# A change to a kernel

A Trainium2 kernel in raw Bass. Each change is traced through the code before it is run; then its result is given, and at the end why.

## The inputs

From the reference program:

~~~python
D_MODEL = 1024
BATCH = 1
SEQ = 512
DEPTH = 2
RMS_EPS = 1e-6
NEG_INF = -1e30
Q_BLOCK = 128
GLA_HEADS = 4
GLA_DK = 64
GLA_DV = 128
GLA_GATE_RANK = 16
GLA_TAU = 16.0
GLA_CHUNK = 64
DSA_HEADS = 4
DSA_HEAD_DIM = 64
IDX_HEADS = 8
IDX_DIM = 32
DSA_TOPK = 256
MLA_HEADS = 4
MLA_Q_RANK = 192
MLA_KV_RANK = 128
MLA_NOPE_DIM = 64
MLA_ROPE_DIM = 32
MLA_V_DIM = 64
MLA_QK_DIM = MLA_NOPE_DIM + MLA_ROPE_DIM
ROPE_THETA = 10000.0
D_FF = 4 * D_MODEL
GLA_WIDTH = GLA_HEADS * GLA_DV
DSA_WIDTH = DSA_HEADS * DSA_HEAD_DIM
MLA_WIDTH = MLA_HEADS * MLA_V_DIM
D_MIX = GLA_WIDTH + DSA_WIDTH + MLA_WIDTH
IN_SPLITS = (
    GLA_HEADS * GLA_DK,
    GLA_HEADS * GLA_DK,
    GLA_WIDTH,
    GLA_WIDTH,
    GLA_GATE_RANK,
    DSA_WIDTH,
    DSA_WIDTH,
    DSA_WIDTH,
    IDX_HEADS * IDX_DIM,
    IDX_DIM,
    IDX_HEADS,
    MLA_Q_RANK,
    MLA_KV_RANK,
    MLA_ROPE_DIM,
)
D_IN = sum(IN_SPLITS)
kernel_name = "hybrid_gla_dsa_mla_parallel_heads"
def setup_inputs(seed: int = 0) -> dict:
    key = jax.random.key(seed)
    ks = jax.random.split(key, 24)
    f32 = jnp.float32
    def dense(k, shape, fan_in, scale=1.0):
        return jax.random.normal(k, shape, f32) * (scale * fan_in ** -0.5)
    def gain(k, shape):
        return 1.0 + 0.02 * jax.random.normal(k, shape, f32)
    res_scale = (2 * DEPTH) ** -0.5
    return {
        "x": jax.random.normal(ks[0], (BATCH, SEQ, D_MODEL), f32),
        "attn_norm": gain(ks[1], (DEPTH, D_MODEL)),
        "w_in": dense(ks[2], (DEPTH, D_MODEL, D_IN), D_MODEL),
        "gla_gate_up": dense(ks[3], (DEPTH, GLA_GATE_RANK, GLA_HEADS * GLA_DK), GLA_GATE_RANK),
        "gla_gate_bias": 0.1 * jax.random.normal(ks[4], (DEPTH, GLA_HEADS * GLA_DK), f32),
        "gla_out_norm": gain(ks[5], (DEPTH, GLA_HEADS, GLA_DV)),
        "dsa_q_norm": gain(ks[6], (DEPTH, DSA_HEAD_DIM)),
        "dsa_k_norm": gain(ks[7], (DEPTH, DSA_HEAD_DIM)),
        "dsa_out_norm": gain(ks[8], (DEPTH, DSA_HEADS, DSA_HEAD_DIM)),
        "mla_q_latent_norm": gain(ks[9], (DEPTH, MLA_Q_RANK)),
        "mla_kv_latent_norm": gain(ks[10], (DEPTH, MLA_KV_RANK)),
        "mla_w_uq": dense(ks[11], (DEPTH, MLA_Q_RANK, MLA_HEADS * MLA_QK_DIM), MLA_Q_RANK),
        "mla_w_ukv": dense(ks[12], (DEPTH, MLA_KV_RANK, MLA_HEADS * (MLA_NOPE_DIM + MLA_V_DIM)), MLA_KV_RANK),
        "mla_q_norm": gain(ks[13], (DEPTH, MLA_QK_DIM)),
        "mla_k_norm": gain(ks[14], (DEPTH, MLA_QK_DIM)),
        "mla_out_norm": gain(ks[15], (DEPTH, MLA_HEADS, MLA_V_DIM)),
        "w_out": dense(ks[16], (DEPTH, D_MIX, D_MODEL), D_MIX, res_scale),
        "mlp_norm": gain(ks[17], (DEPTH, D_MODEL)),
        "w_up": dense(ks[18], (DEPTH, D_MODEL, D_FF), D_MODEL),
        "w_down": dense(ks[19], (DEPTH, D_FF, D_MODEL), D_FF, res_scale),
    }
def setup_inputs(seed=0):
    import zlib
    import numpy as np
    out = dict(_drawn_inputs(seed))
    spreads = {}
    factors = {'gla_gate_bias': 3.843,
     'gla_out_norm': 6.698,
     'dsa_q_norm': 6.673,
     'dsa_k_norm': 6.726,
     'dsa_out_norm': 6.32,
     'mla_q_latent_norm': 7.266,
     'mla_kv_latent_norm': 4.711,
     'mla_q_norm': 6.879,
     'mla_k_norm': 7.346,
     'mla_out_norm': 5.911,
     'mlp_norm': 3.119}
    for name, (base, spread) in spreads.items():
        noise = np.random.default_rng([zlib.crc32(name.encode()), seed]).standard_normal(out[name].shape)
        drawn = base * np.exp(spread * noise) if base else spread * noise
        out[name] = __import__('jax').numpy.asarray(drawn.astype(out[name].dtype))
    for name, factor in factors.items():
        out[name] = (out[name] * factor).astype(out[name].dtype)
    return out
~~~

## The kernel

This version passes the check below. Parts that the changes do not touch are left out, as marked.

~~~python
from contextlib import ExitStack
import numpy as np
import concourse.bass as bass
from concourse import mybir
F32 = mybir.dt.float32
F32R = mybir.dt.float32r
ALU = mybir.AluOpType
ACT = mybir.ActivationFunctionType
P = 128
T = 512
D = 1024
KB = D // P
TB = T // P
# ... lines 14 to 18 left out
GLA_H, GLA_DK, GLA_DV, RANK, TAU, CHUNK = 4, 64, 128, 16, 16.0, 64
H, DH = 4, 64
IDX_H, IDX_D = 8, 32
MIXED = [0, 1, 2, 3, 6, 7, 4, 5]
TOPK = min(256, T // 4)
SEL_AT = {1: 0, 2: 2 * P, 3: 5 * P, 4: 9 * P}
Q_RANK, KV_RANK, NOPE, ROPE = 192, 128, 64, 32
QK = NOPE + ROPE
NCHUNK = T // CHUNK
# ... lines 28 to 30 left out
UNITS = ["iq0", "iq1", "small", "dv", "dv", "dv", "cq", "ckv", "dq0", "dq1", "dk0", "dk1",
         "gq0", "gq1", "gk0", "gk1", "gg0", "gg1", "gg2", "gg3", "gv", "gv", "gv", "gv"]
N_IN = len(UNITS)
# ... lines 34 to 48 left out
C_BLK = C_ID + P
# ... lines 50 to 61 left out
    def at(self, layer, k):
        return self.sem, layer * self.per + (self.start + k + 1)
N_ATT = 2 * H * TB
LEAD, LAG, PLANES = 3, 2, 4
PAIR = 2 * TB
# ... lines 67 to 69 left out
TURNING = ["gs0"] + [f"lg{j}" for j in range(LEAD)]
for _j in range(N_ATT):
    TURNING += [f"lg{_j + LEAD}"] if _j + LEAD < N_ATT else []
    TURNING += [f"gs{SCORE_SLOT[_j]}"] if _j in SCORE_SLOT else []
    TURNING += [f"gst{STAT_SLOT[_j]}"] if _j in STAT_SLOT else []
USES = (
    [("iq0", 0), ("xstat", 6), ("iq1", 1), ("rcol", 7), ("small", 0),
     ("dv0", 4), ("dv1", 5), ("dv2", 6), ("dv3", 7), ("cq", 1), ("glr", 6)]
    + [(f"rel{i}", 2 + i % 2) for i in range(3 * IDX_H)]
    + [("ckv", 0), ("gz0", 4), ("gz1", 5), ("dq0", 1), ("cqst", 6), ("ckvst", 7)]
    + [("dq1", 0), ("dqst0", 2), ("mq0", 4), ("dk0", 1), ("mqst0", 6), ("mrot0", 7)]
    + [("dqst1", 3), ("mq1", 5), ("dk1", 0), ("mqst1", 6), ("mrot1", 7), ("dkst0", 2), ("mq2", 4)]
    + [("gq0", 1), ("mqst2", 6), ("mrot2", 7), ("dkst1", 3), ("mq3", 5)]
    + [("gq1", 0), ("mqst3", 6), ("mrot3", 7), ("krot", 2), ("mk0", 4)]
    + [("gk0", 1), ("mkst0", 6), ("mk1", 5), ("gk1", 0), ("mkst1", 7), ("mk2", 4)]
# ... lines 85 to 92 stand in the diff
    + [(f"aost{b}", 7) for b in range(2 * H // 2)]
    + [(f"out{d}", 4 + d % 2) for d in range(KB)] + [("mstat", 6)]
)
NO_FILL = ("ao0", "ao1", "ao2", "ao3")
class Banks:
    def __init__(self, ctx, nc):
        self.place, self.per, self.fills = {}, [0] * 8, [0] * 8
# ... lines 100 to 108 left out
    def filled(self, l, name):
        b, _, k = self.place[name]
        return self.fill[b], l * self.fills[b] + (k + 1)
    def vacant(self, l, name):
        b, k, _ = self.place[name]
        return self.free[b], l * self.per[b] + (k + 1)
    def freed(self, l, name):
        b, k, _ = self.place[name]
        return self.free[b], l * self.per[b] + (k + 2)
    def on_fill(self, name):
        return self.fill[self.place[name][0]], 1
    def on_read(self, name):
        return self.free[self.place[name][0]], 1
# ... lines 122 to 127 left out
def build_trunk(nc, x_in, stream, params, consts, out):
    with ExitStack() as ctx:
# ... lines 130 to 143 left out
        xgh, xh0 = place("xgh", [P, KB, T], F32R)
        xgl, xl0 = place("xgl", [P, KB, T], F32R)
        raw, _ = place("raw", [P, 2, 1024])
        wh, _ = place("wh", [P, 2, 1024], F32R)
        wl, _ = place("wl", [P, 2, 1024], F32R)
        gqp, g0 = place("gqp", [P, GLA_H, T])
        kinv, _ = place("kinv", [P, 2, T])
        ke, ke0 = place("ke", [P, 2, TB, 256])
        gvt, _ = place("gvt", [P, TB, GLA_H * GLA_DV])
        e1, _ = place("e1", [P, 2, T])
# ... lines 154 to 166 left out
        st, _ = place("st", [P, NCHUNK, 2, GLA_DV], at=a0)
# ... lines 168 to 187 left out
        rcol, _ = place("rcol", [P, TB])
# ... lines 189 to 196 left out
        blk = con[:, C_BLK:C_BLK + P]
# ... lines 198 to 207 left out
        B = Banks(ctx, nc)
# ... lines 209 to 226 left out
        zeroed = S("zeroed", 6)
# ... lines 228 to 247 left out
        mix_ready = S("mix_ready", KB)
# ... lines 249 to 285 left out
        def _(pool):
# ... lines 287 to 301 left out
            with pool.Fori(0, DEPTH) as l:
                pool.wait_ge(*x_ready.at(l, -1))
                alone(pool)
                pool.memset(ikp[:], 0.0).then_inc(zeroed.sem, 1)
                pool.memset(dqp[:], 0.0).then_inc(zeroed.sem, 1)
                pool.memset(gqp[:], 0.0).then_inc(zeroed.sem, 1)
                pool.wait_ge(*lo_ready.at(l, POOL_LOW[0] + AHEAD - 1))
                for u in POOL_LOW:
# ... lines 310 to 312 left out
                    if u == 7:
                        pool.wait_ge(*B.filled(l, "rel23"))
                        alone(pool)
                        pool.memset(sct[:], 0.0).then_inc(zeroed.sem, 1)
                    if u == 19:
                        pool.wait_ge(*B.filled(l, "mv1"))
                        alone(pool)
                    if u in (19, 21):
                        pool.memset(ke[:, (u - 19) // 2], 0.0).then_inc(zeroed.sem, 1)
# ... lines 322 to 325 left out
                def add_share(g, d):
                    pool.wait_ge(dn_freed[d % 2].sem, l * 16 + g * 4 + (d // 2 + 2))
                    pool.tensor_tensor(x[:, d], x[:, d], rsb[:, d % 2], ALU.add).then_inc(x_ready.sem, 1)
# ... lines 329 to 337 left out
        def _(pe):
            def weights_ready(l, u):
                pe.wait_ge(*lo_ready.at(l, u))
            def n_block(k):
                return slice(k * P, (k + 1) * P)
            def feature_unit(l, u, name, act_h, act_l, order=range(KB), before=None):
                s = u % 2
                weights_ready(l, u)
                pe.wait_ge(*B.vacant(l, name))
                bank = B[name]
                order = list(order)
                for n, k in enumerate(order):
                    if before is not None:
                        before(k)
                    wk_h, wk_l = wh[:, s, n_block(k)], wl[:, s, n_block(k)]
                    last = n == len(order) - 1
                    pe.matmul(bank[:], wk_l, act_h[:, k], start=(n == 0), stop=False)
                    pe.matmul(bank[:], wk_h, act_h[:, k], start=False, stop=False)
                    m = pe.matmul(bank[:], wk_h, act_l[:, k], start=False, stop=last)
                m.then_inc(*B.on_fill(name))
            def token_units(l, u0, blocks, width, stem):
                for i, (ka, kb) in enumerate(blocks):
# ... lines 360 to 362 left out
                    for tb in range(TB):
                        bank = B[f"{stem}{tb}"]
                        if i == 0:
                            pe.wait_ge(*B.vacant(l, f"{stem}{tb}"))
                        for k in range(ka, kb):
# ... lines 368 to 371 left out
                            last = k == KB - 1
# ... lines 373 to 375 left out
                        if i == len(blocks) - 1 and tb < TB - 1:
                            m.then_inc(*B.on_fill(f"{stem}{tb}"))
                    if i == len(blocks) - 1:
                        m.then_inc(*B.on_fill(f"{stem}{TB - 1}"))
                    else:
                        m.then_inc(token_spent.sem, 1)
            def stat(l, name, lhsT, rhs, rows=P):
                pe.wait_ge(*nsq_ready.at(l, norm_index(name)))
                pe.wait_ge(*B.vacant(l, name))
                pe.matmul(B[name][0:rows, :], lhsT, rhs, start=True, stop=True).then_inc(*B.on_fill(name))
            def sq_of(name):
                return sqb[:, norm_index(name) % 2]
            pe.wait_ge(*ones_ready.at(0, 0))
            with pe.Fori(0, DEPTH) as l:
# ... lines 390 to 393 left out
                def total(name, half):
                    pe.wait_ge(*sq_summed.at(l, half * KB + KB - 1))
                    pe.wait_ge(*B.vacant(l, name))
                    pe.matmul(B[name][:], ones[:], lnb[:], start=True, stop=True).then_inc(*B.on_fill(name))
                def mla_q(h):
                    name = f"mq{h}"
                    pe.wait_ge(*nrs_used.at(l, 0))
                    pe.wait_ge(*B.vacant(l, name))
# ... lines 402 to 404 left out
                    pe.matmul(B[name][0:QK], par[0:64, c:c + QK], cqn[0:64, 1], start=False, stop=True)\
                        .then_inc(*B.on_fill(name))
                def mla_q_rest(h):
                    stat(l, f"mqst{h}", ones[0:QK, 0:QK], sq_of(f"mqst{h}")[0:QK], QK)
                    pe.wait_ge(*qg_ready.at(l, h))
                    pe.wait_ge(*B.vacant(l, f"mrot{h}"))
                    alone(pe)
                    pe.matmul(B[f"mrot{h}"][64:QK], con[64:QK, C_ROT:C_ROT + ROPE], tf[64:QK, h % 2],
                              start=True, stop=True).then_inc(*B.on_fill(f"mrot{h}"))
                def mla_k(h):
                    name = f"mk{h}"
                    pe.wait_ge(*nrs_used.at(l, 1))
                    pe.wait_ge(*B.vacant(l, name))
                    c = W_UKV + h * (NOPE + DH)
                    pe.matmul(B[name][0:NOPE], par[:, c:c + NOPE], ckvn[:], start=True, stop=True)\
                        .then_inc(*B.on_fill(name))
                def mla_k_stat(h):
# ... lines 422 to 424 left out
                    pe.wait_ge(*B.vacant(l, name))
                    pe.matmul(B[name][0:QK], ones[0:NOPE, 0:QK], sq_of(name)[0:NOPE], start=True, stop=False)
                    pe.matmul(B[name][0:QK], ones[64:QK, 0:QK], cqn[64:QK, 1], start=False, stop=True)\
                        .then_inc(*B.on_fill(name))
                def mla_v(i):
                    name = f"mv{i}"
                    pe.wait_ge(*B.vacant(l, name))
# ... lines 432 to 436 left out
                    m.then_inc(*B.on_fill(name))
# ... lines 438 to 445 left out
                pe.wait_ge(*B.vacant(l, "rcol"))
                for tb in range(TB):
                    m = pe.transpose(B["rcol"][:, tb * P:(tb + 1) * P], rb[:, tb * P:(tb + 1) * P], ident)
                m.then_inc(*B.on_fill("rcol"))
# ... lines 450 to 454 left out
                pe.wait_ge(*B.vacant(l, "glr"))
# ... lines 456 to 458 left out
                m.then_inc(*B.on_fill("glr"))
                pe.wait_ge(*B.freed(l, "iq1"))
                pe.wait_ge(*ik_ready.at(l, 3))
                for i, (qb, h) in enumerate(REL):
                    pe.wait_ge(*B.vacant(l, f"rel{i}"))
                    n = (qb + 1) * P
                    pe.matmul(B[f"rel{i}"][:, 0:n], iqT[:, h // 4, qb * P:(qb + 1) * P], ikp[:, h % 4, 0:n],
                              start=True, stop=True).then_inc(*B.on_fill(f"rel{i}"))
                unit(7)
                pe.wait_ge(*B.freed(l, "glr"))
                for pr in range(2):
                    pe.wait_ge(*B.vacant(l, f"gz{pr}"))
                    pe.matmul(B[f"gz{pr}"][:], par[0:RANK, W_GATE + pr * P:W_GATE + (pr + 1) * P], glrs[:],
                              start=True, stop=True).then_inc(*B.on_fill(f"gz{pr}"))
                unit(8)
                pe.wait_ge(*nsq_ready.at(l, 0))
                pe.wait_ge(*B.vacant(l, "cqst"))
                pe.matmul(B["cqst"][:], ones[:], sqb[:, 0], start=True, stop=False)
                pe.matmul(B["cqst"][:], ones[0:64, :], lnb[0:64], start=False, stop=True)\
                    .then_inc(*B.on_fill("cqst"))
# ... lines 479 to 497 left out
                pe.wait_ge(*B.vacant(l, "krot"))
                alone(pe)
                pe.matmul(B["krot"][64:QK], con[64:QK, C_ROT:C_ROT + ROPE], kT[64:QK, 2],
                          start=True, stop=True).then_inc(*B.on_fill("krot"))
# ... lines 502 to 514 left out
                unit(18)
                mla_v(1)
                for pr in range(2):
                    pe.wait_ge(*kend_ready.at(l, pr))
                    pe.wait_ge(*B.vacant(l, f"ketr{pr}"))
                    for tb in range(TB):
                        m = pe.transpose(B[f"ketr{pr}"][:, tb * P:(tb + 1) * P],
                                         tf[:, pr, tb * P:(tb + 1) * P], ident)
# ... lines 523 to 542 stand in the diff
                    pe.wait_ge(*B.vacant(l, f"gs{h}"))
                    for tb in range(TB):
                        tk = slice(tb * P, (tb + 1) * P)
                        m = pe.matmul(B[f"gs{h}"][:, tk], kinv[:, h // 2, tk], gqp[:, h, tk], start=True, stop=True)
                    m.then_inc(*B.on_fill(f"gs{h}"))
                def gla_out(h):
                    name = f"go{h}"
                    pe.wait_ge(*B.vacant(l, name))
# ... lines 551 to 553 left out
                    for tb in range(TB):
                        pe.matmul(B[name][:, tb * P:(tb + 1) * P], gvt[:, tb, h * GLA_DV:(h + 1) * GLA_DV],
                                  sct[:, h % 2, tb], start=True, stop=False)
                        for c in (2 * tb, 2 * tb + 1):
                            if c == 0:
                                continue
                            m = pe.matmul(B[name][:, c * CHUNK:(c + 1) * CHUNK], st[:, c, h // 2],
                                          gqp[:, h, c * CHUNK:(c + 1) * CHUNK], start=False,
                                          stop=(c % 2 == 1))
                    m.then_inc(*B.on_fill(name))
                def logits(j):
                    i = j % (H * TB)
                    h, qb = divmod(i, TB)
                    name = f"lg{j}"
                    n = (qb + 1) * P
                    pe.wait_ge(*B.vacant(l, name))
                    if j < H * TB:
# ... lines 571 to 573 left out
                    pe.matmul(B[name][:, 0:n], lhs, rhs, start=True, stop=True).then_inc(*B.on_fill(name))
                def turn(j):
                    name = f"pt{j}"
                    pe.wait_ge(*B.vacant(l, name))
                    pe.wait_ge(*pn_ready.at(l, j))
                    for kb in range(j % TB + 1):
                        m = pe.transpose(B[name][:, kb * P:(kb + 1) * P],
                                         probs(j)[:, kb * P:(kb + 1) * P], ident)
                    m.then_inc(*B.on_fill(name))
                def weigh(j):
                    h, qb = divmod(j % (H * TB), TB)
                    name = f"ao{j // PAIR}"
                    hp = h % 2
                    if j % PAIR == 0:
                        pe.wait_ge(*B.vacant(l, name))
                    pe.wait_ge(*B.freed(l, f"pt{j}"))
                    v = vm if j < H * TB else dvt
                    for kb in range(qb + 1):
                        m = pe.matmul(B[name][hp * 64:(hp + 1) * 64, qb * P:(qb + 1) * P],
                                      v[:, kb, h * DH:(h + 1) * DH], probs_t(j)[:, kb * P:(kb + 1) * P],
                                      start=(kb == 0), stop=(kb == qb))
# ... lines 595 to 603 stand in the diff
                    if j in SCORE_SLOT:
                        gla_scores(SCORE_SLOT[j])
                    if j < N_ATT:
                        turn(j)
                    if j in OUT_SLOT:
                        gla_out(OUT_SLOT[j])
                    if j >= LAG:
                        weigh(j - LAG)
# ... lines 612 to 627 stand in the diff
                    for k in range(KB):
                        if before is not None:
                            before(k)
                        pe.matmul(B.t[s][:], wl[:, s, n_block(k)], src_h[:, k], start=(k == 0), stop=False)
                        pe.matmul(B.t[s][:], wh[:, s, n_block(k)], src_h[:, k], start=False, stop=False)
                        m = pe.matmul(B.t[s][:], wh[:, s, n_block(k)], src_l[:, k], start=False, stop=(k == KB - 1))
                    m.then_inc(filled.sem, 1)
                def up_group(g, before=None):
                    with pe.Fori(0, 4) as p:
                        for s in range(2):
                            mlp_unit(s, [(lo_ready.sem, l * N_UNIT + g * 16 + p * 2 + (N_IN + N_OUT + s + 3)),
                                         (up_freed[s].sem, l * 16 + g * 4 + p + 1),
                                         (dn_freed[s].sem, l * 16 + g * 4 + 1)],
                                     xmh, xml, up_filled[s], before if s == 0 else None)
                def down_group(g):
# ... lines 643 to 647 left out
                    with pe.Fori(0, 4) as p:
                        for s in range(2):
                            mlp_unit(s, [(lo_ready.sem, l * N_UNIT + g * 16 + p * 2 + (N_IN + N_OUT + 8 + s + 3)),
# ... lines 651 to 667 left out
        def _(act):
# ... lines 669 to 672 left out
            def split(s, loads):
                act.wait_ge(raw_loaded[s], 16 * loads)
                act.activation(wh[:, s], raw[:, s], ACT.Copy).then_inc(hi_ready.sem, 1)
            act.preload_act_table_set("natural_log_exp_and_others")
            def gained(l, half, k, dst, g):
                act.activation(dst[:, k], x[:, k], ACT.Copy, scale=gain(g + k)).then_inc(xh_ready.sem, 1)
                if k >= 2:
                    act.wait_ge(*sq_summed.at(l, half * KB + k - 2))
# ... lines 681 to 688 left out
            with act.Fori(0, DEPTH) as l:
                links = [0]
                def link(ins):
                    links[0] += 1
                    ins.then_inc(act_chain.sem, 1)
                    act.wait_ge(*act_chain.at(l, links[0] - 1))
# ... lines 695 to 701 left out
                def query_square(h):
                    square(f"mqst{h}", B[f"mq{h}"][0:QK, :], slice(0, QK), wait=B.filled(l, f"mq{h}"))
# ... lines 704 to 707 left out
                    act.activation(tf[0:QK, h % 2], B[f"mq{h}"][0:QK, :], ACT.Copy, scale=gain(G_MQ, 0, QK))\
                        .then_inc(*B.on_read(f"mq{h}"))
                def factor(name, n, rows=P):
                    i = norm_index(name)
                    act.wait_ge(*B.filled(l, name))
                    act.wait_ge(*nrs_ready.at(l, i - 1))
                    act.activation(lnb[0:rows], B[name][0:rows, :], ACT.Ln, scale=1.0 / n, bias=eps[0:rows])\
                        .then_inc(*B.on_read(name))
# ... lines 716 to 718 left out
                def tasks(u):
                    if u == 0:
                        act.wait_ge(*B.filled(l, "xstat"))
                        act.activation(rb[:], B["xstat"][:], ACT.Ln, scale=1.0 / D, bias=eps)\
                            .then_inc(*B.on_read("xstat"))
# ... lines 724 to 732 left out
                    if u == 6:
                        act.wait_ge(*B.filled(l, "glr"))
                        act.activation(glrs[:], B["glr"][0:RANK, :], ACT.Copy).then_inc(*B.on_read("glr"))
                        for i, (qb, h) in enumerate(REL):
                            n = (qb + 1) * P
                            act.wait_ge(*B.filled(l, f"rel{i}"))
                            if i >= 2:
                                act.wait_ge(*rel_used.at(l, i - 2))
                            act.activation(sqb[:, i % 2, 0:n], B[f"rel{i}"][:, 0:n], ACT.Relu)\
                                .then_inc(*B.on_read(f"rel{i}"))
                    if u == 7:
                        for pr in range(2):
                            act.wait_ge(*B.filled(l, f"gz{pr}"))
                            bias = gain(G_BIAS + pr)
                            act.activation(tf[:, pr], B[f"gz{pr}"][:], ACT.Identity, bias=bias)
                            act.activation(e2[:, pr], B[f"gz{pr}"][:], ACT.Abs, bias=bias)\
                                .then_inc(*B.on_read(f"gz{pr}"))
# ... lines 750 to 785 left out
                    if u == 13:
                        factor("mqst3", QK, QK)
                        square("mkst0", B["mk0"][0:NOPE, :], slice(0, NOPE), wait=B.filled(l, "mk0"))
                    if 14 <= u <= 17:
                        if u < 17:
                            h = u - 13
                            square(f"mkst{h}", B[f"mk{h}"][0:NOPE, :], slice(0, NOPE), wait=B.filled(l, f"mk{h}"))
                        factor(f"mkst{u - 14}", QK, QK)
                    if u in (17, 18):
                        i = u - 17
                        act.wait_ge(*B.filled(l, f"mv{i}"))
                        act.activation(vm[:, 2 * i:2 * i + 2], B[f"mv{i}"][:].rearrange("p (t c) -> p t c", t=2), ACT.Copy)\
                            .then_inc(*B.on_read(f"mv{i}"))
# ... lines 799 to 808 left out
                    if u == 5:
                        for tb in range(2):
                            act.wait_ge(*B.filled(l, f"dv{tb}"))
                            act.wait_ge(*B.freed(l, "rcol"))
                            act.activation(dvt[:, tb], B[f"dv{tb}"][:, 0:DVW], ACT.Copy, scale=rcol[:, tb:tb + 1])\
                                .then_inc(*B.on_read(f"dv{tb}"))
                    if u == 22:
                        act.wait_ge(*zeroed.at(l, 5))
                        for pr in range(2):
                            act.wait_ge(*B.filled(l, f"ketr{pr}"))
# ... lines 819 to 821 left out
                            act.activation(ke[64:P, 1, :, cols], src[64:P], ACT.Copy).then_inc(*B.on_read(f"ketr{pr}"))
                    if u == 23:
                        for tb in range(2):
                            act.wait_ge(*B.filled(l, f"gv{tb}"))
                            act.activation(gvt[:, tb], B[f"gv{tb}"][:], ACT.Copy, scale=rcol[:, tb:tb + 1])\
                                .then_inc(*B.on_read(f"gv{tb}"))
# ... lines 828 to 830 left out
                def mix_high(j, k):
                    act.wait_ge(*mixf_ready.at(l, j))
                    act.activation(xgh[:, k], tf[:, j % 2], ACT.Copy).then_inc(mixh_ready.sem, 1)
                def exponentials(j):
                    n = (j % TB + 1) * P
# ... lines 836 to 838 left out
                def turned(j):
                    n = (j % TB + 1) * P
                    act.wait_ge(*B.filled(l, f"pt{j}"))
                    if j >= PLANES:
                        act.wait_ge(*weighed.at(l, j - PLANES))
                    act.activation(probs_t(j, n), B[f"pt{j}"][:, 0:n], ACT.Copy)\
                        .then_inc(*B.on_read(f"pt{j}"))
                def out_square(b):
                    square(f"aost{b}", B[f"ao{b}"][:], wait=weighed.at(l, PAIR * (b + 1) - 1))
                def out_mix(b):
                    factor(f"aost{b}", DH)
                    mix_high(4 + b, MIXED[4 + b])
                for j in range(LEAD - 1):
                    exponentials(j)
                for j in range(N_ATT):
                    if j + LEAD - 1 < N_ATT:
                        exponentials(j + LEAD - 1)
                    turned(j)
                    if j - 1 in OUT_SLOT:
                        h = OUT_SLOT[j - 1]
                        square(f"gst{h}", B[f"go{h}"][:], wait=B.filled(l, f"go{h}"))
                    if j in STAT_SLOT:
                        factor(f"gst{STAT_SLOT[j]}", GLA_DV)
                    if j - 1 in STAT_SLOT:
# ... lines 863 to 869 stand in the diff
                for d in range(KB):
                    next_unit(N_IN + d)
                    act.wait_ge(*B.freed(l, f"out{d}"))
                    gained(l, 1, d, xmh, G_MLP)
                def hidden_group(g):
                    with act.Fori(0, 4) as p:
                        for s in range(2):
                            act.wait_ge(up_filled[s].sem, l * 16 + g * 4 + p + 1)
# ... lines 878 to 890 left out
                for d in range(KB):
# ... lines 892 to 895 left out
                    gained(l + 1, 0, d, xgh, G_ATTN)
        @block.vector
        def _(vec):
# ... lines 899 to 902 left out
            def low_part(s, hi_wait):
                vec.wait_ge(*hi_wait)
                vec.tensor_tensor(wl[:, s], raw[:, s], wh[:, s], ALU.subtract).then_inc(lo_ready.sem, 1)
# ... lines 906 to 908 left out
            def gained_low(l, half, k, dst_h, dst_l, g):
                vec.wait_ge(*xh_ready.at(l, half * KB + k))
                vec.scalar_tensor_tensor(dst_l[:, k], x[:, k], gain(g + k), dst_h[:, k],
                                         ALU.mult, ALU.subtract).then_inc(xl_ready.sem, 1)
# ... lines 913 to 918 left out
            with vec.Fori(0, DEPTH) as l:
                links = [0]
                def link(ins):
                    links[0] += 1
                    ins.then_inc(vec_chain.sem, 1)
                    vec.wait_ge(*vec_chain.at(l, links[0] - 1))
# ... lines 925 to 927 left out
                def evacuate(name, dst, rows=slice(0, P), factor=None):
                    vec.wait_ge(*B.filled(l, name))
                    f = rb[rows] if factor is None else factor
                    vec.tensor_tensor(dst, B[name][rows, :], f, ALU.mult).then_inc(*B.on_read(name))
# ... lines 932 to 953 left out
                def dsa_queries(pr):
                    f = use_factor(f"dqst{pr}")
                    if pr == 0:
                        vec.wait_ge(*zeroed.at(l, 1))
                    for hp in range(2):
                        r = slice(64 * hp, 64 * hp + 64)
                        op = vec.scalar_tensor_tensor(dqp[r, 2 * pr + hp], dqr[r, pr], gain(G_DQ, r.start, r.stop),
                                                      f[r], ALU.mult, ALU.mult)
                    op.then_inc(nrs_used.sem, 1)
                def dsa_keys(pr):
                    f = use_factor(f"dkst{pr}")
                    vec.scalar_tensor_tensor(dkn[:, pr], dkn[:, pr], gain(G_DK), f, ALU.mult, ALU.mult)\
                        .then_inc(nrs_used.sem, 1)
                def mla_gain(h):
                    vec.wait_ge(*B.freed(l, f"mq{h}"))
                    vec.tensor_tensor(qT[64:QK, h], tf[64:QK, h % 2], cos, ALU.mult).then_inc(qg_ready.sem, 1)
                def mla_queries(h):
                    vec.wait_ge(*B.filled(l, f"mrot{h}"))
                    vec.wait_ge(*qg_ready.at(l, h))
                    after(vec.tensor_tensor(tf[64:QK, h % 2], B[f"mrot{h}"][64:QK, :], sin, ALU.mult),
                          B.on_read(f"mrot{h}")[0], B.freed(l, f"mrot{h}")[1])
                    link(vec.tensor_tensor(tf[64:QK, h % 2], tf[64:QK, h % 2], qT[64:QK, h], ALU.add))
                    f = use_factor(f"mqst{h}")
                    after(vec.tensor_tensor(qT[0:QK, h], tf[0:QK, h % 2], f[0:QK], ALU.mult),
                          nrs_used.sem, nrs_used.at(l, norm_index(f"mqst{h}"))[1])
                def mla_keys(h):
                    f = use_factor(f"mkst{h}")
                    vec.scalar_tensor_tensor(kT[0:NOPE, h], B[f"mk{h}"][0:NOPE, :], gain(G_MK, 0, NOPE), f[0:NOPE],
                                             ALU.mult, ALU.mult).then_inc(*B.on_read(f"mk{h}"))
                    vec.tensor_tensor(kT[64:QK, h], kT[64:QK, 3], f[64:QK], ALU.mult).then_inc(nrs_used.sem, 1)
                def silu(h):
                    vec.wait_ge(*gexp_ready.at(l, h))
                    link(vec.reciprocal(pb[:, h % 2], pb[:, h % 2]))
                    vec.tensor_tensor(gg[:, h], gg[:, h], pb[:, h % 2], ALU.mult).then_inc(gg_ready.sem, 1)
                def tasks(u):
                    if u == 0:
# ... lines 990 to 995 stand in the diff
                        vec.wait_ge(*zeroed.at(l, 0))
                        vec.tensor_tensor(ikp[64:96, 2], B["small"][64:96, :], rb[64:96], ALU.mult)\
                            .then_inc(ik_ready.sem, 1)
                        vec.tensor_tensor(kT[64:QK, 0], B["small"][96:P, :], rb[96:P], ALU.mult)\
                            .then_inc(*B.on_read("small"))
                        vec.wait_ge(*B.freed(l, "small"))
                        vec.tensor_scalar(kT[64:QK, 2], kT[64:QK, 0], gain(G_MK, 64, QK), None, ALU.mult)\
# ... lines 1003 to 1013 stand in the diff
                            vec.tensor_scalar(dvt[:, tb], B[f"dv{tb}"][:, 0:DVW], rcol[:, tb:tb + 1], None, ALU.mult)\
                                .then_inc(*B.on_read(f"dv{tb}"))
                        vec.wait_ge(*B.freed(l, "dv1"))
                        vec.wait_ge(*B.freed(l, "dv2"))
                        vec.wait_ge(*B.freed(l, "dv3"))
                        link(vec.tensor_scalar(iws[:], dvt[:, 1:4, H * DH:H * DH + IDX_H],
                                               float(IDX_H * IDX_D) ** -0.5, None, ALU.mult))
                    if u == 6:
                        evacuate("cq", cqn[:, 0])
                        for i, (qb, h) in enumerate(REL):
# ... lines 1024 to 1026 left out
                            after(vec.scalar_tensor_tensor(dst, sqb[:, i % 2, 0:n], iws[:, qb - 1, h:h + 1],
                                                           causal(qb) if h == 0 else dst, ALU.mult, ALU.add),
                                  rel_used.sem, rel_used.at(l, i)[1])
                    if u == 7:
                        evacuate("ckv", ckvn[:])
                        for pr in range(2):
                            vec.wait_ge(*gate_ready.at(l, pr))
                            link(vec.scalar_tensor_tensor(e1[:, pr], tf[:, pr], 0.0, e2[:, pr],
                                                          ALU.min, ALU.subtract))
                            vec.tensor_tensor_scan(tf[:, pr], con[:, C_SCAN:C_SCAN + T], e1[:, pr], 0.0,
                                                   ALU.mult, ALU.add).then_inc(decay_ready.sem, 1)
                    if u in (8, 9):
                        evacuate(f"dq{u - 8}", dqr[:, u - 8])
                    if u == 8:
                        f = use_factor("cqst")
                        vec.scalar_tensor_tensor(cqn[:, 0], cqn[:, 0], gain(G_QLAT), f, ALU.mult, ALU.mult)
                        vec.scalar_tensor_tensor(cqn[0:64, 1], cqn[0:64, 1], gain(G_QLAT + 1, 0, 64), f[0:64],
                                                 ALU.mult, ALU.mult).then_inc(nrs_used.sem, 1)
# ... lines 1045 to 1060 left out
                    if u in (12, 13):
                        pr = u - 12
                        vec.wait_ge(*exp_ready.at(l, pr))
                        vec.wait_ge(*zeroed.at(l, 2))
                        link(vec.scalar_tensor_tensor(kinv[:, pr], rb[:], GLA_DK ** -0.5, e1[:, pr],
                                                      ALU.mult, ALU.mult))
                        vec.wait_ge(*B.filled(l, f"gq{pr}"))
                        vec.tensor_tensor(gqp[0:64, 2 * pr], B[f"gq{pr}"][0:64, :], kinv[0:64, pr], ALU.mult)
                        vec.tensor_tensor(gqp[64:P, 2 * pr + 1], B[f"gq{pr}"][64:P, :], kinv[64:P, pr], ALU.mult)\
                            .then_inc(*B.on_read(f"gq{pr}"))
# ... lines 1071 to 1074 left out
                    if u == 13:
                        mla_queries(3)
                        vec.wait_ge(*B.filled(l, "krot"))
# ... lines 1078 to 1081 left out
                    if u in (14, 15):
                        pr = u - 14
                        link(vec.tensor_tensor(e2[:, pr], e2[:, pr], rb[:], ALU.mult))
                        vec.wait_ge(*B.filled(l, f"gk{pr}"))
                        vec.tensor_tensor(kinv[:, pr], B[f"gk{pr}"][:], e2[:, pr], ALU.mult)\
                            .then_inc(*B.on_read(f"gk{pr}"))
                        vec.wait_ge(*B.freed(l, f"gk{pr}"))
                        dec = e1[:, pr].rearrange("p (c t) -> p c t", t=CHUNK)[:, :, CHUNK - 1:CHUNK]
                        vec.tensor_tensor(tf[:, pr].rearrange("p (c t) -> p c t", t=CHUNK),
                                          kinv[:, pr].rearrange("p (c t) -> p c t", t=CHUNK),
                                          dec.to_broadcast([P, NCHUNK, CHUNK]), ALU.mult)\
# ... lines 1093 to 1099 left out
                    if u == 23:
                        for tb in range(2, TB):
                            vec.wait_ge(*B.filled(l, f"gv{tb}"))
                            vec.tensor_scalar(gvt[:, tb], B[f"gv{tb}"][:], rcol[:, tb:tb + 1], None, ALU.mult)\
                                .then_inc(*B.on_read(f"gv{tb}"))
# ... lines 1105 to 1107 left out
                done = 0
                for u in range(N_IN):
                    if u not in POOL_LOW:
                        low_part(u % 2, hi_ready.at(l, u + AHEAD))
                    tasks(u)
                    select_steps(done, per_slot.get(u, 0))
                    done += per_slot.get(u, 0)
                assert done == steps
# ... lines 1116 to 1140 stand in the diff
                        vec.wait_ge(*B.filled(l, f"go{h - 2}"))
                    src = B[f"gs{h}"][:].rearrange("p (t c) -> p t c", t=TB)
                    for hp in range(2):
                        r = slice(64 * hp, 64 * hp + 64)
                        m = con[r, C_GM:C_GM + CHUNK].unsqueeze(1).to_broadcast([64, TB, CHUNK])
                        op = vec.tensor_tensor(sct[r, h % 2, :, r], src[r, :, r], m, ALU.mult)
                    op.then_inc(*B.on_read(f"gs{h}"))
                def mix(j, name, bank, g, gate=None):
                    f = use_factor(name)
                    op = vec.scalar_tensor_tensor(tf[:, j % 2], B[bank][:], gain(g), f, ALU.mult, ALU.mult)
                    op.then_inc(*B.on_read(bank))
# ... lines 1152 to 1154 left out
                    else:
                        vec.tensor_tensor(tf[:, j % 2], tf[:, j % 2], gg[:, gate], ALU.mult)\
                            .then_inc(mixf_ready.sem, 1)
                    vec.sem_inc(nrs_used.sem, 1)
                def mix_low(j):
                    vec.wait_ge(*mixh_ready.at(l, j))
                    vec.tensor_tensor(xgl[:, MIXED[j]], tf[:, j % 2], xgh[:, MIXED[j]], ALU.subtract)\
                        .then_inc(mix_ready.sem, 1)
                def mask_max(j):
                    qb = j % TB
                    n = (qb + 1) * P
                    scale = (QK if j < H * TB else DH) ** -0.5
                    mask = scores_of(qb) if j >= H * TB and qb >= 1 else causal(qb)
                    vec.wait_ge(*B.filled(l, f"lg{j}"))
                    if j >= PLANES:
                        vec.wait_ge(*B.filled(l, f"pt{j - PLANES}"))
                    alone(vec)
                    vec.tensor_tensor_reduce(probs(j, n), B[f"lg{j}"][:, 0:n], mask, -scale, 3.4e38,
                                             ALU.add, ALU.min, nb[:, j:j + 1]).then_inc(*B.on_read(f"lg{j}"))
                def normalise(j):
                    n = (j % TB + 1) * P
                    vec.wait_ge(*p_ready.at(l, j))
                    link(vec.reciprocal(rinv[:, j:j + 1], rsum[:, j:j + 1]))
                    vec.tensor_scalar(probs(j, n), probs(j, n), rinv[:, j:j + 1], None, ALU.mult)\
# ... lines 1179 to 1187 stand in the diff
                        normalise(j + 1)
                    if j + LEAD < N_ATT:
                        mask_max(j + LEAD)
                    if j - 1 in SCORE_SLOT:
                        masked_scores(SCORE_SLOT[j - 1])
                    if j - 1 in STAT_SLOT:
                        h = STAT_SLOT[j - 1]
# ... lines 1195 to 1203 stand in the diff
                vec.wait_ge(*lo_ready.at(l, N_IN + AHEAD - 1))
                for d in range(KB):
                    low_part(d % 2, hi_ready.at(l, N_IN + d + AHEAD))
                    vec.wait_ge(*B.filled(l, f"out{d}"))
                    vec.tensor_tensor(x[:, d], x[:, d], B[f"out{d}"][:], ALU.add).then_inc(*B.on_read(f"out{d}"))
                    gained_low(l, 1, d, xmh, xml, G_MLP)
                def hidden_group(g):
                    with vec.Fori(0, 4) as p:
                        for s in range(2):
                            vec.wait_ge(hh_ready.sem, l * 32 + g * 8 + p * 2 + (s + 1))
                            vec.tensor_tensor(sqb[:, s], tf[:, s], tf[:, s], ALU.mult).then_inc(hid_ready.sem, 1)
# ... lines 1215 to 1217 left out
                            low_part(s, (hi_ready.sem, l * N_UNIT + g * 16 + p * 2 + (N_IN + N_OUT + AHEAD + 1 + s)))
                def share(g, p, s):
                    vec.wait_ge(dn_filled[s].sem, l * 16 + g * 4 + p + 1)
                    vec.wait_ge(x_ready.sem, l * 32 + g * 8 + p * 2 + (7 + s))
                    vec.tensor_tensor(rsb[:, s], B.t[s][:], rb[:], ALU.mult).then_inc(dn_freed[s].sem, 1)
                    low_part(s, (hi_ready.sem, l * N_UNIT + g * 16 + p * 2 + (N_IN + N_OUT + 8 + AHEAD + 1 + s)))
# ... lines 1224 to 1226 left out
                vec.wait_ge(*B.filled(l, "mstat"))
                vec.tensor_scalar(rb[:], B["mstat"][:], 1.0 / D, EPS, ALU.mult, ALU.add).then_inc(*B.on_read("mstat"))
# ... lines 1229 to 1308 left out
def constant_block():
# ... lines 1310 to 1320 left out
    half = ROPE // 2
# ... lines 1322 to 1344 left out
~~~

## The check

Each version is built for the chip and then run in the instruction-level simulator with its race detector on. The run must end, and the outputs must be finite and agree with the reference within bounds. A version can fail by a data race, a semaphore race, a deadlock, NaN or inf, wrong values, a read of memory that it has not written, or a refusal by the build. The simulator fills memory that was never written with NaN and refuses most reads of bytes that still belong to an earlier tile.

## Change 1, to the kernel above

~~~diff
--- before.py
+++ after.py
@@ -85,8 +85,9 @@
     + [("gg0", 1), ("mkst2", 6), ("mk3", 5), ("gg1", 0), ("mkst3", 7), ("mv0", 4)]
     + [("gg2", 1), ("mv1", 5), ("ketr0", 2), ("ketr1", 3), ("gg3", 0)]
     + [("gv0", 4), ("gv1", 5), ("gv2", 6), ("gv3", 7)]
+    + [(name, (2, 3, 6)[i % 3]) for i, name in enumerate(TURNING[:1 + LEAD])]
     + [("inc00", 4), ("inc01", 5), ("inc10", 6), ("inc11", 7)]
-    + [(name, (2, 3, 6)[i % 3]) for i, name in enumerate(TURNING)]
+    + [(name, (2, 3, 6)[i % 3]) for i, name in enumerate(TURNING) if i > LEAD]
     + [(f"go{h}", 7 * (h % 2)) for h in range(GLA_H)]
     + [(f"pt{j}", 4 + j % 2) for j in range(N_ATT)]
     + [(f"ao{b}", 1 - b % 2) for b in range(2 * H // 2)]
@@ -523,20 +524,6 @@
                     m.then_inc(*B.on_fill(f"ketr{pr}"))
                 unit(19)
                 token_units(l, 20, [(0, 2), (2, 4), (4, 6), (6, 8)], GLA_H * GLA_DV, "gv")
-                for tb in range(TB):
-                    pe.wait_ge(*B.freed(l, f"gv{tb}"))
-                pe.wait_ge(*B.freed(l, "ketr1"))
-                for pr in range(2):
-                    for half in range(2):
-                        name = f"inc{pr}{half}"
-                        pe.wait_ge(*B.vacant(l, name))
-                        for c in range(4 * half, min(4 * half + 4, NCHUNK - 1)):
-                            for hp in range(2):
-                                h = 2 * pr + hp
-                                m = pe.matmul(B[name][hp * 64:(hp + 1) * 64, (c % 4) * P:(c % 4 + 1) * P],
-                                              ke[:, c % 2, c // 2, h * GLA_DK:(h + 1) * GLA_DK],
-                                              gvt[:, c // 2, h * GLA_DV:(h + 1) * GLA_DV], start=True, stop=True)
-                        m.then_inc(*B.on_fill(name))
                 pe.wait_ge(*B.freed(l, "gq1"))
                 pe.wait_ge(*B.freed(l, "gk1"))
                 def gla_scores(h):
@@ -595,9 +582,38 @@
                     m.then_inc(weighed.sem, 1)
                 pe.wait_ge(*nrs_used.at(l, norm_index("mkst3")))
                 pe.wait_ge(*B.freed(l, "mv1"))
+                FIRST_OUT = {N_ATT - 1: (0, 2), N_ATT: (2, 4), N_ATT + 1: (4, KB - 1)}
+                def first_out(n0, n1):
+                    s = N_IN % 2
+                    if n0 == 0:
+                        weights_ready(l, N_IN)
+                        pe.wait_ge(*B.vacant(l, "out0"))
+                    for n in range(n0, n1):
+                        k = MIXED[n]
+                        pe.wait_ge(*mix_ready.at(l, n))
+                        wk_h, wk_l = wh[:, s, n_block(k)], wl[:, s, n_block(k)]
+                        pe.matmul(B["out0"][:], wk_l, xgh[:, k], start=(n == 0), stop=False)
+                        pe.matmul(B["out0"][:], wk_h, xgh[:, k], start=False, stop=False)
+                        m = pe.matmul(B["out0"][:], wk_h, xgl[:, k], start=False, stop=(n == KB - 1))
+                    if n1 == KB:
+                        m.then_inc(*B.on_fill("out0"))
                 gla_scores(0)
                 for j in range(LEAD):
                     logits(j)
+                for tb in range(TB):
+                    pe.wait_ge(*B.freed(l, f"gv{tb}"))
+                pe.wait_ge(*B.freed(l, "ketr1"))
+                for pr in range(2):
+                    for half in range(2):
+                        name = f"inc{pr}{half}"
+                        pe.wait_ge(*B.vacant(l, name))
+                        for c in range(4 * half, min(4 * half + 4, NCHUNK - 1)):
+                            for hp in range(2):
+                                h = 2 * pr + hp
+                                m = pe.matmul(B[name][hp * 64:(hp + 1) * 64, (c % 4) * P:(c % 4 + 1) * P],
+                                              ke[:, c % 2, c // 2, h * GLA_DK:(h + 1) * GLA_DK],
+                                              gvt[:, c // 2, h * GLA_DV:(h + 1) * GLA_DV], start=True, stop=True)
+                        m.then_inc(*B.on_fill(name))
                 for j in range(N_ATT + LAG):
                     if j + LEAD < N_ATT:
                         logits(j + LEAD)
@@ -612,16 +628,15 @@
                     if j in STAT_SLOT:
                         h = STAT_SLOT[j]
                         stat(l, f"gst{h}", ones[:], sq_of(f"gst{h}"))
-                    if j % PAIR == LAG + 1 and j > PAIR:
+                    if j % PAIR == LAG + 2 and j > PAIR:
                         b = j // PAIR - 1
                         stat(l, f"aost{b}", blk, sq_of(f"aost{b}"))
-                def mix_part(k):
-                    if k == MIXED[1]:
-                        stat(l, "aost3", blk, sq_of("aost3"))
-                    pe.wait_ge(*mix_ready.at(l, MIXED.index(k)))
-                for d in range(KB):
-                    feature_unit(l, N_IN + d, f"out{d}", xgh, xgl, order=MIXED,
-                                 before=mix_part if d == 0 else None)
+                    if j in FIRST_OUT:
+                        first_out(*FIRST_OUT[j])
+                stat(l, "aost3", blk, sq_of("aost3"))
+                first_out(KB - 1, KB)
+                for d in range(1, KB):
+                    feature_unit(l, N_IN + d, f"out{d}", xgh, xgl, order=MIXED)
                 def mlp_unit(s, waits, src_h, src_l, filled, before=None):
                     for w in waits:
                         pe.wait_ge(*w)
@@ -863,7 +878,7 @@
                         mix_high(STAT_SLOT[j - 1], STAT_SLOT[j - 1])
                     if j % PAIR == LAG and j > PAIR:
                         out_square(j // PAIR - 1)
-                    if j % PAIR == LAG + 2 and j > PAIR:
+                    if j % PAIR == LAG + 3 and j > PAIR:
                         out_mix(j // PAIR - 1)
                 out_square(3)
                 out_mix(3)
@@ -990,6 +1005,11 @@
                         evacuate("iq0", iqT[:, 0])
                     if u == 1:
                         evacuate("iq1", iqT[:, 1])
+                        vec.wait_ge(*B.filled(l, "rcol"))
+                        vec.tensor_copy(rcol[:].unsqueeze(2),
+                                        B["rcol"][:].rearrange("p (t c) -> p t c", t=TB)[:, :, 0:1])\
+                            .then_inc(*B.on_read("rcol"))
+                        vec.wait_ge(*B.freed(l, "rcol"))
                     if u == 2:
                         vec.wait_ge(*B.filled(l, "small"))
                         link(vec.tensor_tensor(cqn[0:64, 1], B["small"][0:64, :], rb[0:64], ALU.mult))
@@ -1003,11 +1023,6 @@
                             .then_inc(kr_ready.sem, 1)
                         vec.wait_ge(*kr_ready.at(l, 0))
                         vec.tensor_tensor(kT[64:QK, 3], kT[64:QK, 2], cos, ALU.mult).then_inc(krg_ready.sem, 1)
-                        vec.wait_ge(*B.filled(l, "rcol"))
-                        vec.tensor_copy(rcol[:].unsqueeze(2),
-                                        B["rcol"][:].rearrange("p (t c) -> p t c", t=TB)[:, :, 0:1])\
-                            .then_inc(*B.on_read("rcol"))
-                        vec.wait_ge(*B.freed(l, "rcol"))
                     if u == 5:
                         for tb in range(2, TB):
                             vec.wait_ge(*B.filled(l, f"dv{tb}"))
@@ -1116,25 +1131,6 @@
                 for qb in (3, 2, 1):
                     vec.wait_ge(*taken[qb])
                     link(vec.tensor_scalar(scores_of(qb), scores_of(qb), TAKEN * 0.5, NEG, ALU.is_gt, ALU.mult))
-                vec.wait_ge(*zeroed.at(l, 3))
-                for pr in range(2):
-                    for c in range(NCHUNK - 1):
-                        name = f"inc{pr}{c // 4}"
-                        inc = B[name][:, (c % 4) * P:(c % 4 + 1) * P]
-                        if c % 4 == 0:
-                            vec.wait_ge(*B.filled(l, name))
-                        last = c % 4 == 3 or c == NCHUNK - 2
-                        if c == 0:
-                            op = vec.tensor_copy(st[:, 1, pr], inc)
-                        else:
-                            op = vec.scalar_tensor_tensor(st[:, c + 1, pr], st[:, c, pr],
-                                                          e1[:, pr, c * CHUNK + CHUNK - 1:c * CHUNK + CHUNK], inc,
-                                                          ALU.mult, ALU.add)
-                        if last:
-                            op.then_inc(*B.on_read(name))
-                            vec.wait_ge(*B.freed(l, name))
-                        else:
-                            link(op)
                 def masked_scores(h):
                     vec.wait_ge(*B.filled(l, f"gs{h}"))
                     if h >= 2:
@@ -1179,9 +1175,28 @@
                         .then_inc(pn_ready.sem, 1)
                 def out_mix(b):
                     mix(4 + b, f"aost{b}", f"ao{b}", (G_MLA if b < 2 else G_DSA) + b % 2)
+                vec.wait_ge(*zeroed.at(l, 3))
                 masked_scores(0)
                 for j in range(LEAD):
                     mask_max(j)
+                for pr in range(2):
+                    for c in range(NCHUNK - 1):
+                        name = f"inc{pr}{c // 4}"
+                        inc = B[name][:, (c % 4) * P:(c % 4 + 1) * P]
+                        if c % 4 == 0:
+                            vec.wait_ge(*B.filled(l, name))
+                        last = c % 4 == 3 or c == NCHUNK - 2
+                        if c == 0:
+                            op = vec.tensor_copy(st[:, 1, pr], inc)
+                        else:
+                            op = vec.scalar_tensor_tensor(st[:, c + 1, pr], st[:, c, pr],
+                                                          e1[:, pr, c * CHUNK + CHUNK - 1:c * CHUNK + CHUNK], inc,
+                                                          ALU.mult, ALU.add)
+                        if last:
+                            op.then_inc(*B.on_read(name))
+                            vec.wait_ge(*B.freed(l, name))
+                        else:
+                            link(op)
                 normalise(0)
                 for j in range(N_ATT):
                     if j + 1 < N_ATT:
@@ -1195,9 +1210,9 @@
                         mix(h, f"gst{h}", f"go{h}", G_GLA + h, gate=h)
                     if j - 2 in STAT_SLOT:
                         mix_low(STAT_SLOT[j - 2])
-                    if j % PAIR == LAG + 2 and j > PAIR:
+                    if j % PAIR == LAG + 3 and j > PAIR:
                         out_mix(j // PAIR - 1)
-                    if j % PAIR == LAG + 3 and j > PAIR:
+                    if j % PAIR == LAG + 4 and j > PAIR:
                         mix_low(4 + j // PAIR - 1)
                 out_mix(3)
                 mix_low(7)
~~~

### Trace

1. Hunks in order.
   - `USES`: `TURNING[:4]` (gs0, lg0, lg1, lg2; banks 2, 3, 6, 2) moves ahead of the `inc` names.
   - PE: the wait and matmul block for `inc` leaves its place after the gv units, and returns after `logits(0..2)`.
   - PE: `first_out` is added, building out0 (bank 4) at j = 31, 32, 33 and once after the loop.
   - PE: the `aost` stat moves from residue 3 to 4 (mod 8), and `aost3` goes after the loop.
   - Scalar: `out_mix` moves from residue 4 to 5.
   - Vector: the `rcol` copy (bank 7) moves from u == 2 to u == 1.
   - Vector: the recurrence into `st` moves after `mask_max(0..2)`. `zeroed` index 3 is waited on before `masked_scores(0)`.
   - Vector: `out_mix` moves to residue 5 and `mix_low` to residue 6.

2. Bank numbering. The second comprehension is `enumerate(TURNING) if i > LEAD`. It keeps the original i, so i = 4 is bank 3 and i = 5 is bank 6. No name is lost or doubled: the slice holds i = 0..3 and the filter starts at 4. Only bank 6 changes its order, from gv2, inc10, lg1 to gv2, lg1, inc10. PE now fills lg1 in `logits(1)` and inc10 afterwards. Vector reads lg1 in `mask_max(1)` and inc10 afterwards. Fill and free counts follow the table on both sides.

3. Can the early logits deadlock? gs0 needs ketr0 freed and lg0 needs ketr1 freed, both from the Scalar task at u == 22. lg1 needs gv2 freed, from Vector at u == 23. lg2 (bank 2) needs gs0 read, which `masked_scores(0)` does first in the new Vector order. Then inc10 needs lg1 read; `mask_max(1)` stands before the recurrence and needs no `inc`. Afterwards `filled(inc00)` is met by PE. Each edge points backwards, so there is no cycle.

4. PE waits `B.freed(l, "gv2")` after lg1 was issued. The bank 6 free count may already include the lg1 read. Can that read stand in for the gv2 read? lg1's own `vacant` wait needs the same count first, so the value is already reached. The same holds for ketr1 and lg0 on bank 3.

5. Which buffers are now written before the inc matmuls have read theirs? These matmuls read `ke` and `gvt`. The newly earlier writes are `sct` by `masked_scores(0)`, `probs(0..2)` and `nb` by `mask_max`, and the Scalar results of the first `exponentials`.
   `ke` came with an offset `ke0`, so some name may share its bytes. The pool clears `ke` only after `B.filled(l, "mv1")`, and mv reads a latent buffer such as `ckvn`. An earlier tenant that mv reads would explain both the offset and that wait. The placement of `probs` is left out, so a shared address can be neither shown nor excluded.
   `probs_t` is not at issue: `turned(0)` needs pt0 in bank 4, whose vacancy needs inc00 read. Anything PE read up to the gv units is ordered by the fills of gs0 and lg0, since the skill page on TensorE says matmuls complete in program order.

6. `sct` and `st`. `zeroed.at(l, 3)` is the fourth clear (ikp, dqp, gqp, sct), and it is still waited on before the first write of `sct`. `st` is written later than before. Could it share bytes with `probs`? In the old order `st` was written first and then read by `gla_out` while `probs` rotated through its planes, so an overlap would already have broken the passing version. Its inputs `e1` and bank `inc` are not touched by the three masks. Each step still uses `link(op)` or waits on `freed`, so the same-engine read after write stays ordered, as the Trainium skill on VectorE requires.

7. The readers of `st`: `gla_out(h)` has its waits partly left out. Its names resolve through the table, and go1 in bank 7 still follows inc11. PE issues every inc before the j loop, so no new circular wait appears.

8. `rcol` at u == 1. Vector waits on the rcol fill before it reaches tasks(2). PE needs `rb`, made from xstat, and bank 7, which is free at that point. If PE has unit 2 in front of the transposes, its weights come from `low_part` with index u + AHEAD, issued before `tasks(1)`, so they are ready for AHEAD of at least 1. The table also puts rcol before small. The consumer at u == 5 waits on `freed(rcol)`. The u == 2 body does not read `rcol`. This closes.

9. Residues. For b = 0, 1, 2:
   - Scalar squares at j = 10, 18, 26.
   - PE runs the stat at 12, 20, 28.
   - Scalar factors at 13, 21, 29, and Vector mixes at 13, 21, 29.
   - Vector runs `mix_low` at 14, 22, 30.

   The largest is 30 < 32, so none is dropped, and `j // PAIR - 1` gives 0, 1, 2. PE at 28 needs the square from 26. Scalar at 29 needs pt29, hence normalise(29), which Vector issues at its iteration 28. No edge comes back. Does ao2 in bank 1 wait too long for ao0? `weigh(16)` runs at PE j = 18 and ao0 is read at Vector 13. ao3 is needed at PE 26 and ao1 is read at 21.
   Could the later aost order cross a gst? aost0 shares bank 7 after go3, so the GLA heads must finish earlier, and moving aost later only widens that gap. `tf[:, j % 2]` sees mix(4) and `mix_low(4)` one iteration apart, then nothing until 21.

10. `first_out`. At j = 31 it takes n = 0, 1; at 32, n = 2, 3; at 33, n = 4, 5, 6; finally n = 7. `start` holds only for n = 0 and `stop` for n = 7. `MIXED` gives k = 0, 1, 2, 3, 6, 7, 4, 5, the same order as before. The slot is s = 24 % 2 = 0, as in `feature_unit`.
    `vacant(out0)` needs pt30 read. Scalar `turned(30)` needs weighed(26), which PE gave at j = 28. This closes.
    The weights of unit 24 come from `low_part` during the N_IN loop, given AHEAD of at least 1.
    At j = 33, `mix_ready.at(l, 6)` is Vector's `mix_low(6)` at 30, which needs nothing from PE 33.

11. The open group in bank 4. During j = 31..33 PE also writes pt31 (bank 5), ao3 (bank 0) and later aost3 (bank 7). No other `start` falls in bank 4, so by the skill page on PSUM the written bits of out0 stay. Nobody reads bank 4 until `B.filled(out0)`, incremented once when n1 == KB.

12. The tail. Scalar `out_square(3)` needs weighed 31. `weigh(31)` runs at j = 33, before `first_out(4, 7)` in that same iteration. PE then runs `stat("aost3")`, which lets Scalar factor and Vector mix_low(7) proceed; `first_out(7, 8)` waits on mix_ready index 7. `range(1, KB)` supplies out1..out7, so no output is missed. Their blocks are all ready, since PE has passed every mix wait.

13. Forecast. No printed line gives a cycle, a wrong count or a lost output. The riskiest new access is `mask_max(0..2)` writing `probs` before the inc matmuls read `ke` and `gvt`. The printed waits explain `ke0` by an earlier tenant, but the placement of `probs` is unseen and leaves a residual chance of a data race. Next comes the split out0 group, closed by its bank 4 order and the `mix_ready` waits. A pass is expected.

Verdict before the run: it passes the check (chance of passing: 80 in 100).

### Result

The version passed the check.

## Why change 1 passed

A near version deadlocked:

~~~text
DeadlockException: Deadlock detected!
simulate(): machine quiescent with 11 timeline(s) still parked — deadlock:
  Core 0: PE waits for ACT, ACT waits for DVE, DVE waits for PE.
  The program has branches, so an instruction said to be still to come may never run.
  Core 0: PE is stuck at I-1588 (Matmult, kernel.py:560): bank6_freed (Sem114) is 12 and must be >= 13. ACT I-2939 (Activation, kernel.py:736) adds 1 on each pass of its loop, and ACT is stuck in that loop at I-3615; 25 more instructions would add to it.
[cut]
~~~

From that version to this one:

~~~diff
--- before.py
+++ after.py
@@ -86,6 +86,7 @@
     + [("gg2", 1), ("mv1", 5), ("ketr0", 2), ("ketr1", 3), ("gg3", 0)]
     + [("gv0", 4), ("gv1", 5), ("gv2", 6), ("gv3", 7)]
+    + [(name, (2, 3, 6)[i % 3]) for i, name in enumerate(TURNING[:1 + LEAD])]
     + [("inc00", 4), ("inc01", 5), ("inc10", 6), ("inc11", 7)]
-    + [(name, (2, 3, 6)[i % 3]) for i, name in enumerate(TURNING)]
+    + [(name, (2, 3, 6)[i % 3]) for i, name in enumerate(TURNING) if i > LEAD]
     + [(f"go{h}", 7 * (h % 2)) for h in range(GLA_H)]
     + [(f"pt{j}", 4 + j % 2) for j in range(N_ATT)]
~~~

The change moves PE's `inc` matmuls behind `logits(0)` to `logits(2)`, so bank 6 is filled in the order gv2, lg1, inc10. `vacant` derives its count from a name's place in `USES`, so the table must list the same order. `TURNING[:1 + LEAD]` in front of the `inc` names does that.

In bank 6 ten names precede gv2, so gv2 has k = 10. Now lg1 has k = 11, and its wait in layer 0 is 12, exactly what gv2's read leaves. inc10 has k = 12 and waits for 13, which `mask_max(1)` gives before the recurrence.

The near version's table had inc10 at k = 11 and lg1 at k = 12. PE was stuck with bank6_freed "12 and must be >= 13". The message's line 560 is the matmul of `logits`: it is line 574 of the first kernel, less the 14 lines of the moved `inc` block. With a count of 13 in layer 0 it is `logits(1)`, which asked for the read of inc10, a name that PE fills only afterwards. DVE is then likely in `mask_max(1)`, waiting for lg1's fill before it reaches the recurrence. The message names an ACT instruction as an adder, but the missing increment is, by these counts, DVE's read of inc10.

The rule comes from the code: the order of names on a bank in `USES` must be PE's issue order and the readers' order. The message's 12 and 13 confirm it.

On a chip. No chip run of this version is shown, and a pass in the simulator leaves that open.

The trace in hindsight. The forecast was right. Steps 2 and 3 decided it: bank 6 becomes "gv2, lg1, inc10", and "lg1 needs gv2 freed", with lg1's read before the recurrence. Recounted, the waits are 12 for lg1 and 13 for inc10. Step 5 guessed at an earlier tenant of `ke` and left the placement of `probs` open, since those lines are left out; the pass settles, for the simulator, that no race arises there. Step 8 rested on the left-out `AHEAD`. Step 13 ranked that unseen overlap as the riskiest access, although the table order was the point where a near version in fact broke.

To carry over. When matmuls that fill shared PSUM banks are moved on PE and the semaphore counts come from a table of uses, compare, bank by bank, the table's order with PE's issue order and the readers' order, and compute the awaited count for each name that changed place.
